# A change to a kernel

A Trainium2 kernel in raw Bass for eight cores. Each change is traced through the code before it is run; then its result is given, and at the end why.

## The inputs

From the reference program:

~~~python
D_MODEL = 1024
BATCH = 8
SEQ = 4096
DEPTH = 2
N_MIXERS = 2
D_FF = 2816
CONV_WIDTH = 31
ATTN_GROUPS = ((128, 1), (512, 4), (2048, 16))
N_GROUPS = len(ATTN_GROUPS)
HEADS_PER_GROUP = 8
HEAD_DIM = 128
QKV_COLS = N_GROUPS * 3 * HEADS_PER_GROUP * HEAD_DIM
ATTN_OUT = HEADS_PER_GROUP * HEAD_DIM
ATTN_BLOCK = 128
NORM_EPS = 1e-6
N_CONV_LAYERS = (DEPTH + N_MIXERS - 1) // N_MIXERS
N_ATTN_LAYERS = DEPTH // N_MIXERS
kernel_name = "hybrid_conformer_conv_dilated_attn_macaron"
def setup_inputs(seed: int = 0) -> dict:
    key = jax.random.key(seed)
    ks = jax.random.split(key, 16)
    nrm = lambda k, shape, scale: jax.random.normal(k, shape, jnp.float32) * scale
    return {
        "x": nrm(ks[0], (BATCH, SEQ, D_MODEL), 1.0),
        "norm_g": 1.0 + nrm(ks[1], (DEPTH, 3, D_MODEL), 0.02),
        "ffn_w_in": nrm(ks[2], (DEPTH, 2, D_MODEL, 2 * D_FF), D_MODEL ** -0.5),
        "ffn_w_out": nrm(ks[3], (DEPTH, 2, D_FF, D_MODEL), D_FF ** -0.5),
        "conv_w_pw1": nrm(ks[4], (N_CONV_LAYERS, D_MODEL, 2 * D_MODEL), D_MODEL ** -0.5),
        "conv_b_pw1": nrm(ks[5], (N_CONV_LAYERS, 2 * D_MODEL), 0.01),
        "conv_w_dw": nrm(ks[6], (N_CONV_LAYERS, CONV_WIDTH, D_MODEL), CONV_WIDTH ** -0.5),
        "conv_b_dw": nrm(ks[7], (N_CONV_LAYERS, D_MODEL), 0.01),
        "conv_norm_g": 1.0 + nrm(ks[8], (N_CONV_LAYERS, D_MODEL), 0.02),
        "conv_w_pw2": nrm(ks[9], (N_CONV_LAYERS, D_MODEL, D_MODEL), D_MODEL ** -0.5),
        "conv_b_pw2": nrm(ks[10], (N_CONV_LAYERS, D_MODEL), 0.01),
        "attn_w_qkv": nrm(ks[11], (N_ATTN_LAYERS, D_MODEL, QKV_COLS), D_MODEL ** -0.5),
        "attn_q_norm": 1.0 + nrm(ks[12], (N_ATTN_LAYERS, N_GROUPS, HEAD_DIM), 0.02),
        "attn_k_norm": 1.0 + nrm(ks[13], (N_ATTN_LAYERS, N_GROUPS, HEAD_DIM), 0.02),
        "attn_w_o": nrm(ks[14], (N_ATTN_LAYERS, ATTN_OUT, D_MODEL), ATTN_OUT ** -0.5),
    }
~~~

## The kernel

This version passes the check below. Parts that the changes do not touch are left out, as marked.

~~~python
import collections
import contextlib
import numpy as np
import concourse.bass as bass
import concourse.mybir as mybir
from concourse.bass_utils import run_bass_kernel_spmd
F32 = mybir.dt.float32
BF16 = mybir.dt.bfloat16
AF = mybir.ActivationFunctionType
ALU = mybir.AluOpType
P = 128
D = 1024
DC = 8
FF = 2816
FC = 22
T = 512
NHEAD = 8
DIL = (1, 4, 16)
# ... lines 19 to 29 left out
STQ = "act"
class Res:
    __slots__ = ("w", "r")
    def __init__(self):
        self.w = None
        self.r = {}
def mkres(n):
    return [Res() for _ in range(n)]
# ... lines 38 to 41 left out
class Prog:
    ENG = ("pe", "act", "dve", "pool", "sp")
    def __init__(self, nc):
        self.nc = nc
        self.sem = {e: nc.alloc_semaphore(name="cs_" + e) for e in self.ENG if e != "sp"}
# ... lines 47 to 51 left out
    def chan(self, name):
        c = Chan(self.nc, f"{name}_{len(self.chans)}")
        self.chans.append(c)
        return c
    def op(self, eng, fn, reads=(), writes=(), inc=True, chan=None, chain=False):
# ... lines 57 to 76 left out
        for k, (s, v) in evs.items():
            if eng != "sp" and s is self.sem[eng]:
# ... lines 79 to 83 left out
            waits.append((s, v))
# ... lines 85 to 96 left out
        self.q[eng].append((waits, fn, incs))
# ... lines 98 to 106 left out
    def barrier(self):
        evs = []
        for e in self.ENG:
            if e != "sp" and self.cnt[e] > 0:
                evs.append((self.sem[e], self.cnt[e]))
        for c in self.chans:
            if c.n > 0:
                evs.append((c.sem, c.n * 16))
        for e in self.ENG:
            waits = []
            for s, v in evs:
                if e != "sp" and s is self.sem[e]:
# ... lines 119 to 122 left out
                waits.append((s, v))
            self.q[e].append((waits, None, None))
# ... lines 125 to 147 left out
        self.res = Res()
class WStream:
    def __init__(self, K, kind, slots, plan):
        self.K = K
        self.kind = kind
# ... lines 153 to 174 left out
    def parts(self, idx):
# ... lines 176 to 179 left out
    def issue(self):
        K = self.K
        pg = K.pg
# ... lines 183 to 201 left out
        parts = self.parts(idx)
        k0, k1 = parts[self.part]
        last = self.part == len(parts) - 1
        w = 256 if self.kind == "A" else 128
        st = K.load_part(self.kind, idx, k0, k1)
# ... lines 207 to 224 left out
class Kern:
    def __init__(self, S=4096):
        self.S = S
        self.NT = S // T
        self.nc = bass.Bass("TRN2", target_bir_lowering=False, dynamic_dma_scratch_size=1024)
        self.pg = Prog(self.nc)
# ... lines 231 to 237 left out
        self.loads = collections.deque()
# ... lines 239 to 248 left out
    def srcA(self, idx):
# ... lines 250 to 257 left out
        if idx < 120:
            g, hh = divmod(idx - 96, 8)
            return self.d_qkv, g * 3072 + hh * 128, g * 3072 + 1024 + hh * 128
        g, pr = divmod(idx - 120, 4)
        c0 = g * 3072 + 2048 + pr * 256
# ... lines 263 to 276 left out
    def load_part(self, kind, idx, k0, k1):
        pg = self.pg
# ... lines 279 to 282 left out
        st, stres, ch = self.stageF[s], self.stage_res[s], self.stage_ch[s]
        if kind == "A":
            src, ca, cb = self.srcA(idx)
# ... lines 286 to 294 left out
        else:
            src, kc, c0 = self.srcB(idx)
# ... lines 297 to 300 left out
    def cast_part(self, out, s, n, sres):
        pg = self.pg
        st, stres = self.stageF[s], self.stage_res[s]
# ... lines 304 to 326 left out
        while k not in ws.done:
# ... lines 328 to 336 left out
    def preconv(self):
# ... lines 338 to 344 left out
        for kind, idx in items:
# ... lines 346 to 351 left out
            for k0 in range(0, kc, pn):
# ... lines 353 to 365 left out
                st, stres = self.stageF[s], self.stage_res[s]
                op("pool", lambda e, ob=ob, st=st, n=n: e.tensor_copy(out=ob, in_=st[:, 0:n]), reads=[stres], writes=[ores])
                yield
                op(STQ, lambda e, ob=ob, scr=scr, k0=k0, k1=k1, w=w: e.dma_start(out=scr[:, k0 * w:k1 * w], in_=ob),
# ... lines 370 to 373 left out
            conv.add(idx)
    def pump(self, n=1):
        while n > 0 and self.bg:
# ... lines 377 to 379 left out
            except StopIteration:
                self.bg.popleft()
    def pump2(self):
        if self.bg2:
            try:
                next(self.bg2[0])
            except StopIteration:
                self.bg2.popleft()
# ... lines 388 to 391 left out
    def drain(self, tag=None):
        while self.bg and (tag is None or any(t == tag for t, _ in self.bg)):
            self.pump(1)
    def bank(self):
        b = self.banks[self.bank_i % self.ring]
        self.bank_i += 1
        return b
    def sbank(self):
        self.sb_i += 1
        return self.banks[6 + self.sb_i % 2]
    def dram_in(self, name, shape, dt=F32):
        return self.nc.dram_tensor(name, list(shape), dt, kind="ExternalInput").ap()
    def build(self):
        nc, pg, S, NT = self.nc, self.pg, self.S, self.NT
        op = pg.op
        self.d_x = self.dram_in("x", [S, D])
# ... lines 408 to 414 stand in the diff
        self.d_win = [win[i] for i in range(4)]
        self.d_wout = [wout[i] for i in range(4)]
        self.d_pw1 = self.dram_in("conv_w_pw1", [D, 2 * D])
        self.d_pw2 = self.dram_in("conv_w_pw2", [D, D])
        self.d_qkv = self.dram_in("attn_w_qkv", [D, 9216])
        self.d_wo = self.dram_in("attn_w_o", [D, D])
        self.d_out = nc.dram_tensor("out", [S, D], F32, kind="ExternalOutput").ap()
        wA = nc.dram_tensor("wA", [NA, P, 2048], BF16).ap()
        wB = nc.dram_tensor("wB", [NB, P, FF], BF16).ap()
        self.wA = [wA[i] for i in range(NA)]
        self.wB = [wB[i] for i in range(NB)]
        self.wA_res = mkres(NA)
        self.wB_res = mkres(NB)
        self.xs = nc.dram_tensor("xs", [NT, P, DC * T], F32).ap()
        self.xs_res = mkres(NT)
        self.qk_s = nc.dram_tensor("qk_s", [3, 2, NHEAD, P, S], BF16).ap()
        self.v_s = nc.dram_tensor("v_s", [3, S, D], BF16).ap()
        self.ao_s = nc.dram_tensor("ao_s", [NHEAD, P, S], BF16).ap()
        dg_s = nc.dram_tensor("dg_s", [16, P, 2304], BF16).ap()
        self.dg_s = [dg_s[c] for c in range(16)]
        self.dgs_res = mkres(16)
        up_d = nc.dram_tensor("up_d", [2, DC, P, 512], BF16).ap()
        hs_d = nc.dram_tensor("hs_d", [2, DC, P, 512], BF16).ap()
        self.up_d = [[up_d[s][c] for c in range(DC)] for s in range(2)]
        self.hs_d = [[hs_d[s][c] for c in range(DC)] for s in range(2)]
        self.up_res = [mkres(DC) for _ in range(2)]
        self.hs_res = [mkres(DC) for _ in range(2)]
        self.att_res = Res()
        self.ao_res = Res()
        with contextlib.ExitStack() as top:
            sb = lambda name, shape, dt: top.enter_context(nc.sbuf_tensor(name, list(shape), dt))
            self.ps = top.enter_context(nc.psum_tensor("bank", [P, 4096], F32))
# ... lines 447 to 450 left out
            self.ident_f = sb("ident_f", [P, P], F32)
            self.ones_b = sb("ones_b", [P, P], BF16)
# ... lines 453 to 496 left out
            with contextlib.ExitStack() as es:
                self.sbp = lambda name, shape, dt: es.enter_context(nc.sbuf_tensor("p1_" + name, list(shape), dt))
# ... lines 499 to 535 left out
            with contextlib.ExitStack() as es:
                self.sbp = lambda name, shape, dt: es.enter_context(nc.sbuf_tensor("p2_" + name, list(shape), dt))
# ... lines 538 to 543 left out
            with contextlib.ExitStack() as es:
                self.sbp = lambda name, shape, dt: es.enter_context(nc.sbuf_tensor("p3_" + name, list(shape), dt))
# ... lines 546 to 578 left out
    def alloc_common(self, ns, ng, nh):
        sbp, pg = self.sbp, self.pg
        self.slotsA = [sbp(f"slotA{i}", [P, 2048], BF16) for i in range(6)]
        self.slotsB = [sbp(f"slotB{i}", [P, FF], BF16) for i in range(3)]
        self.xT = [sbp(f"xT{i}", [P, DC, T], F32) for i in range(ns)]
# ... lines 584 to 608 left out
    def alloc_phase1(self):
        sbp, pg = self.sbp, self.pg
# ... lines 611 to 613 left out
        NU = 32 * UW
# ... lines 615 to 625 left out
        q0 = 2 * NU
# ... lines 627 to 675 left out
    def fetch_x(self, s, i):
        src = self.d_x[i * T:(i + 1) * T, :].rearrange("(p b) d -> p b d", b=4)
# ... lines 678 to 686 left out
        for dc in range(DC):
# ... lines 688 to 705 left out
    def store_out(self, s, i):
        op = self.pg.op
        for tb in range(4):
# ... lines 709 to 723 left out
            dst = self.d_out[i * T:(i + 1) * T, :].rearrange("(p b) d -> b p d", b=4)[tb]
# ... lines 725 to 732 left out
    def stat_chunk(self, a, src, src_res, dc):
# ... lines 734 to 741 left out
        dst, dres = (self.accb[a], self.accb_res[a]) if dc == DC - 1 else (acc, self.acc_res[a])
        op("pool", lambda e: e.tensor_tensor(out=dst[:, :], in0=acc[:, :], in1=sq[:, :], op=ALU.add),
           reads=[self.acc_res[a], self.sq_res[k]], writes=[dres])
    def stat_close(self, a, lead=1, poly=False):
        op = self.pg.op
        for _ in range(lead):
# ... lines 748 to 761 left out
        dst, dres = self.rstd[k], self.rstd_res[k]
# ... lines 763 to 768 left out
        for dc in range(DC):
# ... lines 770 to 779 left out
        for dc in range(DC):
# ... lines 781 to 800 left out
    def ffn_out(self, gs, s, slot, sres, dc):
        op = self.pg.op
        xT, xres = self.xT[s], self.xT_res[s]
# ... lines 804 to 811 left out
    def ffn_pair(self, li, gnext, first=False):
# ... lines 813 to 824 left out
        st = [None, None]
        for s, dc in self.order(DC, 1, 2):
# ... lines 827 to 846 left out
        for dc in range(DC):
# ... lines 848 to 851 left out
    def pw1(self, s, c, slot, sres):
# ... lines 853 to 862 left out
        ui = self.ust_i % 4
# ... lines 864 to 870 left out
    def up_read(self, s, c):
# ... lines 872 to 874 left out
        src = self.up_d[s][c].rearrange("(q k) (p m) -> (k p) q m", q=4, p=4)
# ... lines 876 to 908 left out
    def conv_pair(self):
# ... lines 910 to 912 left out
        for _ in range(4):
            self.load_dg()
        st = []
# ... lines 916 to 990 left out
    def h_write(self, s, c, up):
        dst = self.hs_d[s][c].rearrange("(q k) (p m) -> (k p) q m", q=4, p=4)
# ... lines 993 to 997 left out
    def conv_out(self, s, held):
        op = self.pg.op
        h, h_res = self.h[s], self.h_res[s]
        xT, xres = self.xT[s], self.xT_res[s]
        a = self.new_stat()
        for dc in range(DC):
            if dc % 2 == 0 and s == 0:
                held.append(self.wsA.acquire())
            slot, sres = held[dc // 2]
            sv = slot[:, :].rearrange("p (a c) -> p a c", c=256)
            b = self.bank()
            self.mm8(b, sv, dc % 2, h, h_res, sres)
            op("dve", lambda e, b=b, dc=dc: e.scalar_tensor_tensor(out=xT[:, dc, :], in0=b.t[:, :], scalar=self.vcol[:, dc, 10:11],
                                                                   in1=xT[:, dc, :], op0=ALU.add, op1=ALU.add),
               reads=[b.res, xres[dc], self.c_res], writes=[xres[dc]])
            self.stat_chunk(a, xT[:, dc, :], [xres[dc]], dc)
# ... lines 1014 to 1016 left out
        self.bg.append((("norm", s), self.norm_h(a, s, s, 2, 2 if s == 0 else 1)))
    def qk_unit(self, s, i, g, hh, slot, sres):
# ... lines 1019 to 1022 left out
        bi = self.bank_i % self.ring
        bq, bk = self.bank(), self.bank()
        both = self.ps[:, bi * 512:(bi + 2) * 512]
        self.mm8(bq, sv, 0, h, h_res, sres)
        if self.pend is not None:
# ... lines 1028 to 1035 left out
        def tail():
            o0, o1 = self.banks[6], self.banks[7]
            for w, o in ((0, o0), (1, o1)):
                op("pe", lambda e, w=w, o=o: e.matmul(o.t[:, :], self.ones_b[:, :], sqh[:, w * T:(w + 1) * T], start=True, stop=True),
                   reads=[sqr, self.c_res], writes=[o.res], inc=(w == 1))
            op("act", lambda e: e.activation(out=r2, in_=self.ps[:, 3072:4096], func=AF.Ln, bias=self.epsc[:, 1:2]),
               reads=[o0.res, o1.res, self.c_res], writes=[r2r])
            op("act", lambda e: e.activation(out=r2, in_=r2, func=AF.Exp, scale=-0.5), reads=[r2r], writes=[r2r])
            qi = self.qst_i % 3
            self.qst_i += 1
            for w, b in ((0, bq), (1, bk)):
# ... lines 1047 to 1056 stand in the diff
                op("dve", lambda e, ov=ov, iv=iv, rv=rv, col=col: e.scalar_tensor_tensor(
                    out=ov, in0=iv, scalar=self.qkcol[:, col:col + 1], in1=rv, op0=ALU.mult, op1=ALU.mult),
                   reads=[b.res, r2r, self.c_res], writes=[self.qst_res[qi]])
            dst = self.qk_s[g, :, hh, :, i * T:(i + 1) * T].rearrange("w e t -> e w t")
            self.put_store(lambda: op(
                "sp", lambda e: e.dma_start(out=dst, in_=self.qst[qi].rearrange("e (w t) -> e w t", w=2)),
                reads=[self.qst_res[qi]], chan=self.qst_ch[qi]))
        self.pend = tail
    def put_store(self, f):
        while self.qstores:
            self.qstores.pop(0)()
        self.qstores.append(f)
    def qk_flush(self):
        if self.pend is not None:
            self.pend()
            self.pend = None
    def v_unit(self, h, h_res, i, g, pr, slot, sres):
# ... lines 1074 to 1082 left out
        for t2 in range(2):
            b = self.bank()
            for q in range(2):
                tb = t2 * 2 + q
                for dc in range(DC):
                    op("pe", lambda e, b=b, dc=dc, tb=tb, q=q: e.matmul(
                        b.t[:, q * 256:(q + 1) * 256], rows(dc, tb), sv[:, dc, :],
                        start=(dc == 0), stop=(dc == DC - 1)),
                       reads=[sres, h_res[dc]], writes=[b.res], inc=(dc == DC - 1 and q == 1))
            outv = self.vst[k][:, t2 * 2:t2 * 2 + 2, :]
            inv = b.t[:, :].rearrange("p (q c) -> p q c", c=256)
            op("dve", lambda e, outv=outv, inv=inv: e.tensor_copy(out=outv, in_=inv), reads=[b.res], writes=[self.vst_res[k]])
            self.qk_flush()
        c0 = pr * 256
        def store():
            if g == 2:
                for p in range(4):
                    dst = self.v_s[2].rearrange("(b p i a) c -> p i a b c", b=4, p=4, i=self.NT)[p][i][:, :, c0:c0 + 256]
                    op("sp", lambda e, p=p, dst=dst: e.dma_start(out=dst, in_=self.vst[k][32 * p:32 * p + 32, :, :]),
                       reads=[self.vst_res[k]], chan=self.vst_ch[k], chain=(p > 0))
                return
# ... lines 1104 to 1110 stand in the diff
        self.active = "A"
        held = {}
        units = [(0, g, hh) for g in range(3) for hh in range(NHEAD)] + [(1, g, pr) for g in range(3) for pr in range(4)]
        nxt = i + 2 < self.NT
        n = len(units)
        seq = [(s, k) for s, k in self.order(n, 3) if not (s == 1 and k >= n - NDEF)]
        ha, hb, hc = self.hsel
        owed = 0
        for s, k in seq:
            if k == 0:
                self.drain(("norm", s))
# ... lines 1122 to 1124 left out
            kind, g, u = units[k]
            if k == 12 and nxt:
                self.fetch_x(s, i + 2 + s)
            if kind == 0:
# ... lines 1129 to 1131 left out
            if s == 1:
                self.wsA.release()
                if k == n - NDEF - 1:
                    for _ in range(owed):
                        self.wsA.release()
                    owed = -1
            elif k >= n - NDEF:
# ... lines 1139 to 1142 left out
            if kind == 1 and u == 0 and g == 0 and nxt:
                self.bg.append((("load", s), self.load_x(s, i + 2 + s)))
                if s == 1:
                    self.bg.append((("norm", 0), self.norm_x(0, hc)))
            self.tick(1 if kind == 1 else 0)
        if nxt:
            self.drain()
            self.bg.append((("norm", 1), self.norm_x(1, ha)))
# ... lines 1151 to 1154 left out
        for kind, g, u in units[n - NDEF:]:
            self.defer.append(lambda g=g, u=u: late(g, u))
# ... lines 1157 to 1159 left out
        if not nxt:
            while self.defer:
                self.defer.popleft()()
                self.tick()
        while self.qstores:
            self.qstores.pop(0)()
    def load_a(self, i):
        op = self.pg.op
        s, k = i % 3, i % 2
        op("sp", lambda e: e.dma_start(out=self.xT[s][:, :, :].rearrange("p a t -> p (a t)"), in_=self.xs[i]),
           reads=[self.xs_res[i]], writes=self.xT_res[s], chan=self.ch_xin[s])
        op("sp", lambda e: e.dma_start(out=self.aot[k][:, :, :],
                                       in_=self.ao_s[:, :, i * T:(i + 1) * T].rearrange("h e t -> e h t")),
           reads=[self.ao_res], writes=[self.aot_res[k]], chan=self.ch_ao[k])
# ... lines 1174 to 1176 left out
    def wo(self, i):
        op = self.pg.op
        s, k = i % 3, i % 2
        self.drain(("load", i))
        self.active = "B"
        xT, xres = self.xT[s], self.xT_res[s]
        a = self.new_stat()
        for dc in range(DC):
            slot, sres = self.wsB.acquire()
            sv = slot[:, 0:DC * 128].rearrange("p (a c) -> p a c", c=128)
            b = self.bank()
            for hh in range(NHEAD):
# ... lines 1189 to 1369 stand in the diff
    j = np.arange(P)[:, None]
# ... lines 1371 to 1377 stand in the diff
    for p in range(4):
        rows = slice(p, P, 4)
        tab = np.zeros((32, 32, LAG, 4), np.float32)
        for l in range(LAG):
            for s in range(4):
                lag = 4 * l + s - p
                if 0 <= lag < CW:
                    tab[:, :, l, s] = w_dw[CW - 1 - lag].reshape(32, 32).T
        cst[rows, 0:1152] = tab.reshape(32, 1152)
        cst[rows, 1152:1184] = b_dw.reshape(32, 32).T
        cst[rows, 1184:1216] = norm_g.reshape(32, 32).T
        cst[rows, 1216:1248] = np.eye(32, dtype=np.float32)
        cst[rows, 1248 + p:1376:4] = 1.0
    return cst
def make_in_maps(inputs, n_cores=8, S=4096):
    f = lambda a: np.ascontiguousarray(np.asarray(a, dtype=np.float32))
    ident, mask = host_consts()
    vrow = np.concatenate([
# ... lines 1396 to 1400 left out
    ], axis=0)
    qkn = np.concatenate([f(inputs["attn_q_norm"]).reshape(3, 128), f(inputs["attn_k_norm"]).reshape(3, 128)], axis=0)
    shared = {
        "convtab": conv_table(f(inputs["conv_w_dw"]).reshape(CW, D), f(inputs["conv_b_dw"]).reshape(D), f(inputs["conv_norm_g"]).reshape(D)),
        "vrow": f(vrow), "qkn": f(qkn), "ident": ident, "maskneg": mask,
# ... lines 1406 to 1414 left out
    for c in range(n_cores):
        m = dict(shared)
        m["x"] = np.ascontiguousarray(x[c, :S])
        maps.append(m)
# ... lines 1419 to 1424 left out
    res = run_bass_kernel_spmd(k.nc, maps, core_ids=list(range(8)))
    out = np.stack([np.asarray(r["out"], dtype=np.float32) for r in res.results], axis=0)
    return out
~~~

## The check

Each version is built for the chip and then run in the instruction-level simulator with its race detector on. The run must end, and the outputs must be finite and agree with the reference within bounds. A version can fail by a data race, a semaphore race, a deadlock, NaN or inf, wrong values, a read of memory that it has not written, or a refusal by the build. The simulator fills memory that was never written with NaN and refuses most reads of bytes that still belong to an earlier tile.

## Change 1, to the kernel above

~~~diff
--- before.py
+++ after.py
@@ -408,7 +408,7 @@
         d_vrow = self.dram_in("vrow", [NVR, D])
         d_qkn = self.dram_in("qkn", [6, 128])
         d_ident = self.dram_in("ident", [P, P])
-        self.d_mask = self.dram_in("maskneg", [P, 256])
+        self.d_mask = self.dram_in("maskneg", [P, 1024])
         self.d_ctab = self.dram_in("convtab", [P, 1376])
         win = self.dram_in("ffn_w_in", [4, D, 2 * FF])
         wout = self.dram_in("ffn_w_out", [4, FF, D])
@@ -1047,10 +1047,10 @@
                 col = w * 3 + g
                 ov, iv, rv = self.qst[qi][:, w * T:(w + 1) * T], b.t[:, :], r2[:, w * T:(w + 1) * T]
                 if g == 2:
-                    ov = ov.rearrange("x (b n) -> x n b", b=4)
-                    iv = iv.rearrange("x (n b) -> x n b", b=4)
-                    rv = rv.rearrange("x (n b) -> x n b", b=4)
-                elif g == 0:
+                    ov = ov.rearrange("x (b n) -> x b n", b=4)
+                    iv = iv.rearrange("x (n b) -> x b n", b=4)
+                    rv = rv.rearrange("x (n b) -> x b n", b=4)
+                elif g == 0 and w == 1:
                     ov = ov.rearrange("x (m p) -> x p m", p=4)
                     iv = iv.rearrange("x (p m) -> x p m", p=4)
                     rv = rv.rearrange("x (p m) -> x p m", p=4)
@@ -1104,7 +1104,7 @@
             if g == 0:
                 dst = self.v_s[0, i * T:(i + 1) * T, c0:c0 + 256].rearrange("(m p) c -> m p c", p=4)
             else:
-                dst = self.v_s[1].rearrange("(p i m) c -> i m p c", p=4, i=self.NT)[i][:, :, c0:c0 + 256]
+                dst = self.v_s[1, i * T:(i + 1) * T, c0:c0 + 256].rearrange("(p m) c -> m p c", p=4)
             op("sp", lambda e: e.dma_start(out=dst, in_=self.vst[k]), reads=[self.vst_res[k]], chan=self.vst_ch[k])
         self.put_store(store)
     def qkv_pair(self, i):
@@ -1189,181 +1189,255 @@
                 op("pe", lambda e, b=b, sv=sv, hh=hh: e.matmul(b.t[:, :], sv[:, hh, :], self.aot[k][:, hh, :],
                                                                start=(hh == 0), stop=(hh == NHEAD - 1)),
                    reads=[sres, self.aot_res[k]], writes=[b.res], inc=(hh == NHEAD - 1))
-            op("dve", lambda e, b=b, dc=dc: e.tensor_tensor(out=xT[:, dc, :], in0=b.t[:, :], in1=xT[:, dc, :], op=ALU.add),
+            xv = xT[:, dc, :].rearrange("x (p a b) -> x p a b", p=4, a=32)
+            bv = b.t[:, :].rearrange("x (b p a) -> x p a b", b=4, p=4)
+            op("dve", lambda e, xv=xv, bv=bv: e.tensor_tensor(out=xv, in0=bv, in1=xv, op=ALU.add),
                reads=[b.res, xres[dc]], writes=[xres[dc]])
             self.stat_chunk(a, xT[:, dc, :], [xres[dc]], dc)
             self.wsB.release()
             self.tick()
         self.bg.appendleft((("norm", s), self.norm_h(a, s, k, 5, 2)))
     def attention(self):
-        nc, pg, S = self.nc, self.pg, self.S
+        pg, S, NT = self.pg, self.S, self.NT
         op = pg.op
         sbp = self.sbp
+        NB4 = 4
+        NBLK = S // 128
+        CC = S // 4
+        SC = float(np.sqrt(128.0))
         self.ident_b = sbp("ident_b", [P, P], BF16)
-        self.mask_b = sbp("mask_b", [P, 256], BF16)
-        maskf = sbp("maskf", [P, 256], F32)
+        mask_b = sbp("mask_b", [P, 2, 512], BF16)
+        maskf = sbp("maskf", [P, 1024], F32)
         r_m = Res()
+        kraw = sbp("kraw", [P, S], BF16)
+        kraw_res = mkres(4)
+        ch_kr = [pg.chan(f"kraw{c}") for c in range(4)]
+        qs = [sbp(f"qs{i}", [P, S], BF16) for i in range(NB4)]
+        ks = [sbp(f"ks{i}", [P, S], BF16) for i in range(NB4)]
+        vs = [sbp(f"vs{i}", [P, NBLK, P], BF16) for i in range(NB4)]
+        q_res = [mkres(4) for _ in range(NB4)]
+        k_res = [mkres(4) for _ in range(NB4)]
+        v_res = [mkres(4) for _ in range(NB4)]
+        ch_q = [[pg.chan(f"qs{i}_{c}") for c in range(4)] for i in range(NB4)]
+        ch_k = [[pg.chan(f"ks{i}_{c}") for c in range(4)] for i in range(NB4)]
+        ch_v = [[pg.chan(f"vs{i}_{c}") for c in range(4)] for i in range(NB4)]
+        Pt = [sbp(f"Pt{g}", [P, 12, 256], BF16) for g in range(3)]
+        Pt_res = [mkres(12) for _ in range(3)]
+        oacc = sbp("oacc", [P, S], F32)
+        lacc = sbp("lacc", [P, S], F32)
+        oacc_res, lacc_res = mkres(NT), mkres(NT)
+        ot = [sbp(f"ot{i}", [P, T], F32) for i in range(3)]
+        lt = [sbp(f"lt{i}", [P, T], F32) for i in range(3)]
+        aost = [sbp(f"aost{i}", [P, T], BF16) for i in range(3)]
+        ot_res, lt_res, aost_res = mkres(3), mkres(3), mkres(3)
+        ch_ao = [pg.chan(f"aost{i}") for i in range(3)]
+        GO = (2, 0, 1)
+        def load(j, c):
+            if j >= 3 * NHEAD:
+                return
+            hh, g = j // 3, GO[j % 3]
+            bi = j % NB4
+            cs = slice(c * CC, (c + 1) * CC)
+            if g == 2:
+                op("sp", lambda e: e.dma_start(out=kraw[:, cs], in_=self.qk_s[g, 1, hh][:, cs]),
+                   reads=[self.att_res], writes=[kraw_res[c]], chan=ch_kr[c])
+                if c == 3:
+                    for k in range(4):
+                        op("pool", lambda e, k=k: e.tensor_copy(
+                            out=ks[bi][:, :].rearrange("p (r i a) -> p r i a", r=16, i=NT)[:, :, 2 * k:2 * k + 2, :],
+                            in_=kraw[:, k * CC:(k + 1) * CC].rearrange("p (i r a) -> p r i a", r=16, i=2)),
+                           reads=[kraw_res[k]], writes=k_res[bi])
+            else:
+                op("sp", lambda e: e.dma_start(out=ks[bi][:, cs], in_=self.qk_s[g, 1, hh][:, cs]),
+                   reads=[self.att_res], writes=[k_res[bi][c]], chan=ch_k[bi][c])
+            op("sp", lambda e: e.dma_start(out=qs[bi][:, cs], in_=self.qk_s[g, 0, hh][:, cs]),
+               reads=[self.att_res], writes=[q_res[bi][c]], chan=ch_q[bi][c])
+            src = self.v_s[g, cs, hh * 128:(hh + 1) * 128].rearrange("(kb p) e -> p kb e", p=P)
+            op("sp", lambda e: e.dma_start(out=vs[bi][:, c * 8:c * 8 + 8, :], in_=src),
+               reads=[self.att_res], writes=[v_res[bi][c]], chan=ch_v[bi][c])
+        for j in range(NB4):
+            for c in range(4):
+                load(j, c)
         op("sp", lambda e: e.dma_start(out=maskf[:, :], in_=self.d_mask), writes=[r_m], chan=pg.chan("mask"))
-        op("pool", lambda e: e.tensor_copy(out=self.ident_b[:, :], in_=self.ident_f[:, :]), reads=[self.c_res], writes=[self.c_res])
-        op("pool", lambda e: e.tensor_copy(out=self.mask_b[:, :], in_=maskf[:, :]), reads=[r_m], writes=[self.c_res])
-        NBLK = S // 128
-        kraw = sbp("kraw", [P, S], BF16)
-        kraw_res = Res()
-        ch_kr = pg.chan("kraw")
-        NBUF = 3
-        qs = [sbp(f"qs{i}", [P, S], BF16) for i in range(NBUF)]
-        ks = [sbp(f"ks{i}", [P, S], BF16) for i in range(NBUF)]
-        vs = [sbp(f"vs{i}", [P, NBLK, P], BF16) for i in range(NBUF)]
-        qs_res, ks_res, vs_res = mkres(NBUF), mkres(NBUF), mkres(NBUF)
-        ch_q = [pg.chan(f"qs{i}") for i in range(NBUF)]
-        ch_k = [pg.chan(f"ks{i}") for i in range(NBUF)]
-        ch_v = [pg.chan(f"vs{i}") for i in range(NBUF)]
-        Pt = sbp("Pt", [P, NBLK, 256], BF16)
-        Pt_res = mkres(NBLK)
-        oaccs = [sbp(f"oacc{i}", [P, S], F32) for i in range(2)]
-        laccs = [sbp(f"lacc{i}", [P, S], F32) for i in range(2)]
-        oacc_ress, lacc_ress = mkres(2), mkres(2)
-        pend_ao = None
-        aost = sbp("aost", [P, S], BF16)
-        aost_res = Res()
-        ch_ao = pg.chan("aost")
-        SC = float(np.sqrt(128.0))
-        iters = [(hh, g) for hh in range(NHEAD) for g in range(3)]
-        def loads(it):
-            hh, g = iters[it]
-            d = DIL[g]
-            nb = (S // d) // 128
-            bi = it % NBUF
-            op("sp", lambda e, bi=bi, g=g, hh=hh: e.dma_start(out=qs[bi][:, :], in_=self.qk_s[g, 0, hh]),
-               reads=[self.att_res], writes=[qs_res[bi]], chan=ch_q[bi])
-            if g < 2:
-                op("sp", lambda e, bi=bi, g=g, hh=hh: e.dma_start(out=ks[bi][:, :], in_=self.qk_s[g, 1, hh]),
-                   reads=[self.att_res], writes=[ks_res[bi]], chan=ch_k[bi])
+        op("dve", lambda e: e.tensor_copy(out=self.ident_b[:, :], in_=self.ident_f[:, :]), reads=[self.c_res], writes=[self.c_res])
+        op("dve", lambda e: e.tensor_copy(out=mask_b[:, :, :].rearrange("x k c -> x (k c)"), in_=maskf[:, :]),
+           reads=[r_m], writes=[self.c_res])
+        def close(b, kind, parts, cols, dst, res):
+            for n, (lhs, rhs, out, rd) in enumerate(parts):
+                op("pe", lambda e, lhs=lhs, rhs=rhs, out=out, n=n: e.matmul(out, lhs, rhs, start=(n == 0), stop=False),
+                   reads=rd, writes=[b.res], inc=False)
+            if cols is None:
+                mv = mask_b[:, kind, 0:512].rearrange("x (k two c) -> x k two c", k=2, two=2)[:, :, 0, :]
+                bv = b.t[:, 0:256].rearrange("x (k c) -> x k c", k=2)
             else:
-                op("sp", lambda e, g=g, hh=hh: e.dma_start(out=kraw[:, :], in_=self.qk_s[g, 1, hh]),
-                   reads=[self.att_res], writes=[kraw_res], chan=ch_kr)
-                op("pool", lambda e, bi=bi: e.tensor_copy(out=ks[bi][:, :].rearrange("p (r i a) -> p r i a", r=16, i=self.NT),
-                                                          in_=kraw[:, :].rearrange("p (i r a) -> p r i a", r=16, i=self.NT)),
-                   reads=[kraw_res], writes=[ks_res[bi]])
-            for r in range(d):
-                src = self.v_s[g, r * nb * 128:(r + 1) * nb * 128, hh * 128:(hh + 1) * 128].rearrange("(kb p) e -> p kb e", p=P)
-                op("sp", lambda e, bi=bi, src=src, r=r, nb=nb: e.dma_start(out=vs[bi][:, r * nb:(r + 1) * nb, :], in_=src),
-                   reads=[self.att_res], writes=[vs_res[bi]], chan=ch_v[bi], chain=(r > 0))
-        def block(t, g, r, n, nq):
-            if g == 0:
-                return t[:, n * 128:(n + nq) * 128]
-            if g == 1:
-                return t[:, n * T:(n + nq) * T].rearrange("x (j c) -> x j c", j=nq)[:, :, r * 128:r * 128 + 128]
-            return t[:, n * 4 * T:(n + nq) * 4 * T].rearrange("x (j c) -> x j c", j=4 * nq)[:, :, r * 32:r * 32 + 32]
-        def accum(t, g, r, n0, nn):
-            if g == 0:
-                i = n0 // 4
-                return t[:, i * T:(i + 1) * T].rearrange("x (p m) -> x p m", p=4)
-            if g == 1:
-                return t[:, n0 * T:(n0 + nn) * T].rearrange("x (n c) -> x n c", n=nn)[:, :, r * 128:r * 128 + 128]
-            b, p = divmod(r, 4)
-            return t[:, :].rearrange("x (n p a b) -> x n p a b", p=4, a=32, b=4)[:, :, p, :, b]
-        def bview(bt, g, nn):
-            if g == 0:
-                return bt[:, :].rearrange("x (m p) -> x p m", p=4)
-            if g == 1:
-                return bt[:, 0:nn * 128].rearrange("x (n c) -> x n c", n=nn)
-            return bt[:, 0:nn * 128].rearrange("x (n a) -> x n a", a=32)
-        loads(0)
-        loads(1)
-        it = 0
-        for hh in range(NHEAD):
-            oacc, lacc = oaccs[hh % 2], laccs[hh % 2]
-            oacc_res, lacc_res = oacc_ress[hh % 2], lacc_ress[hh % 2]
-            for g in range(3):
-                d = DIL[g]
-                L = S // d
-                nb = L // 128
-                bi = it % NBUF
-                if it + 2 < len(iters):
-                    loads(it + 2)
-                it += 1
-                def scores(r, n0):
-                    for kb in range(n0, min(n0 + 4, nb)):
-                        nq = 2 if kb < nb - 1 else 1
-                        blk = r * nb + kb
-                        b = self.bank()
-                        kap = ks[bi][:, blk * 128:(blk + 1) * 128] if g == 2 else block(ks[bi], g, r, kb, 1)
-                        qap = block(qs[bi], g, r, kb, nq)
-                        op("pe", lambda e, b=b, kap=kap, qap=qap, nq=nq: e.matmul(b.t[:, 0:128 * nq], kap, qap, start=True, stop=False),
-                           reads=[ks_res[bi], qs_res[bi]], writes=[b.res], inc=False)
-                        op("pe", lambda e, b=b, nq=nq: e.matmul(b.t[:, 0:128 * nq], self.ident_b[:, :], self.mask_b[:, 0:128 * nq],
-                                                                start=False, stop=True),
-                           reads=[self.c_res], writes=[b.res])
-                        op("act", lambda e, b=b, blk=blk, nq=nq: e.activation(out=Pt[:, blk, 0:128 * nq], in_=b.t[:, 0:128 * nq],
-                                                                             func=AF.Exp, scale=SC),
-                           reads=[b.res], writes=[Pt_res[blk]])
-                def pv(r, n0):
-                    nn = min(4, nb - n0)
-                    bo, bl = self.bank(), self.bank()
-                    blk0 = r * nb + n0
-                    for n in range(n0, n0 + nn):
-                        blk = r * nb + n
-                        o = bo.t[:, (n - n0) * 128:(n - n0 + 1) * 128]
-                        last = (n == n0 + nn - 1)
-                        if n > 0:
-                            op("pe", lambda e, o=o, bi=bi, blk=blk: e.matmul(o, vs[bi][:, blk - 1, :], Pt[:, blk - 1, 128:256],
-                                                                             start=True, stop=False),
-                               reads=[vs_res[bi], Pt_res[blk - 1]], writes=[bo.res], inc=False)
-                        op("pe", lambda e, o=o, bi=bi, blk=blk, n=n: e.matmul(o, vs[bi][:, blk, :], Pt[:, blk, 0:128],
-                                                                              start=(n == 0), stop=True),
-                           reads=[vs_res[bi], Pt_res[blk]], writes=[bo.res], inc=last)
-                    if n0 == 0:
-                        op("pe", lambda e, bl=bl, blk0=blk0: e.matmul(bl.t[:, 0:128], self.ones_b[:, :], Pt[:, blk0, 0:128],
-                                                                      start=True, stop=True),
-                           reads=[Pt_res[blk0], self.c_res], writes=[bl.res], inc=(nn == 1))
-                        if nn > 1:
-                            op("pe", lambda e, bl=bl, blk0=blk0, nn=nn: e.matmul(bl.t[:, 128:nn * 128], self.ones_b[:, :],
-                                                                                 Pt[:, blk0 + 1:blk0 + nn, 0:128], start=True, stop=False),
-                               reads=[Pt_res[blk0 + q] for q in range(1, nn)], writes=[bl.res], inc=False)
-                            op("pe", lambda e, bl=bl, blk0=blk0, nn=nn: e.matmul(bl.t[:, 128:nn * 128], self.ones_b[:, :],
-                                                                                 Pt[:, blk0:blk0 + nn - 1, 128:256], start=False, stop=True),
-                               reads=[Pt_res[blk0 + q] for q in range(0, nn - 1)], writes=[bl.res])
+                mv, bv = mask_b[:, kind, 0:cols], b.t[:, 0:cols]
+            op("pe", lambda e: e.matmul(bv, self.ident_b[:, :], mv, start=False, stop=True), reads=[self.c_res], writes=[b.res])
+            op("act", lambda e: e.activation(out=dst, in_=bv, func=AF.Exp, scale=SC), reads=[b.res], writes=res)
+        def scores_g(hh, u, z):
+            bi = (3 * hh) % NB4
+            for s in range(2):
+                r = 2 * u + s
+                b = self.bank()
+                qv = qs[bi][:, :].rearrange("x (j c) -> x j c", j=NT)[:, :, r * 32:r * 32 + 32]
+                kv = [ks[bi][:, (2 * r + kb) * 128:(2 * r + kb + 1) * 128] for kb in range(2)]
+                rd = k_res[bi] + q_res[bi]
+                parts = [(kv[0], qv, b.t[:, 0:256].rearrange("x (j c) -> x j c", j=NT), rd),
+                         (kv[1], qv[:, NT // 2:, :], b.t[:, 256:384].rearrange("x (j c) -> x j c", j=NT // 2), rd)]
+                sl = z * 4 + 2 * s
+                close(b, 0, parts, 384, Pt[2][:, sl:sl + 2, :].rearrange("x k c -> x (k c)")[:, 0:384], Pt_res[2][sl:sl + 2])
+        def pv_g(hh, u, z):
+            bi = (3 * hh) % NB4
+            bo, bl = self.bank(), self.bank()
+            pt, pr = Pt[2], Pt_res[2]
+            mm = []
+            for s in range(2):
+                blk, sl = 4 * u + 2 * s, z * 4 + 2 * s
+                o = bo.t[:, s * 256:(s + 1) * 256]
+                mm.append((o[:, 0:128], vs[bi][:, blk, :], pt[:, sl, 0:128], [pr[sl]]))
+                mm.append((o[:, 128:256], vs[bi][:, blk, :], pt[:, sl, 128:256], [pr[sl]]))
+                mm.append((o[:, 128:256], vs[bi][:, blk + 1, :], pt[:, sl + 1, 0:128], [pr[sl + 1]]))
+            ml = [(bl.t[:, :].rearrange("x (k c) -> x k c", k=4), pt[:, z * 4:z * 4 + 4, 0:128], pr[z * 4:z * 4 + 4]),
+                  (bl.t[:, :].rearrange("x (s k c) -> x s k c", s=2, k=2)[:, :, 1, :],
+                   pt[:, z * 4:z * 4 + 4, :].rearrange("x (s k) c -> x s k c", k=2)[:, :, 0, 128:256], pr[z * 4:z * 4 + 4])]
+            accum(bo, mm, [v_res[bi][u // 2]])
+            accum(bl, [(o, self.ones_b[:, :], r, rd) for o, r, rd in ml], [self.c_res])
+            ov = oacc[:, :].rearrange("x (n r a) -> x n r a", n=NT, r=16)[:, :, 2 * u:2 * u + 2, :]
+            lv = lacc[:, :].rearrange("x (n r a) -> x n r a", n=NT, r=16)[:, :, 2 * u:2 * u + 2, :]
+            bov = bo.t[:, :].rearrange("x (s n a) -> x n s a", s=2, n=NT)
+            blv = bl.t[:, :].rearrange("x (s n a) -> x n s a", s=2, n=NT)
+            op("dve", lambda e: e.tensor_copy(out=ov, in_=bov), reads=[bo.res], writes=oacc_res)
+            if u % 2:
+                op("act", lambda e: e.activation(out=lv, in_=blv, func=AF.Identity), reads=[bl.res], writes=lacc_res)
+            else:
+                op("dve", lambda e: e.tensor_copy(out=lv, in_=blv), reads=[bl.res], writes=lacc_res)
+        def accum(b, mm, rd):
+            for n, (o, lhs, rhs, rr) in enumerate(mm):
+                op("pe", lambda e, o=o, lhs=lhs, rhs=rhs, n=n: e.matmul(o, lhs, rhs, start=(n == 0), stop=(n == len(mm) - 1)),
+                   reads=list(rr) + rd, writes=[b.res], inc=(n == len(mm) - 1))
+        def scores_t(hh, i):
+            b0, b1 = (3 * hh + 1) % NB4, (3 * hh + 2) % NB4
+            z = (i % 3) * 4
+            last = i == NT - 1
+            cn = (min(i + 1, NT - 1)) // 2
+            q0 = qs[b0][:, i * T:(i + 1) * T].rearrange("x (p n m) -> x n p m", p=4, n=4)
+            rd0 = [k_res[b0][i // 2], q_res[b0][i // 2], q_res[b0][cn]]
+            rd1 = [k_res[b1][i // 2], q_res[b1][i // 2], q_res[b1][cn]]
+            for jj in range(2):
+                b = self.bank()
+                parts = []
+                cols = 512
+                for n in (2 * jj, 2 * jj + 1):
+                    kb = 4 * i + n
+                    kv = ks[b0][:, kb * 128:(kb + 1) * 128]
+                    c0 = (n - 2 * jj) * 256
+                    if n < 3:
+                        parts.append((kv, q0[:, n:n + 2], b.t[:, c0:c0 + 256].rearrange("x (n p m) -> x n p m", n=2, p=4), rd0))
+                        continue
+                    parts.append((kv, q0[:, 3], b.t[:, c0:c0 + 128].rearrange("x (p m) -> x p m", p=4), rd0))
+                    if last:
+                        cols = 384
                     else:
-                        op("pe", lambda e, bl=bl, blk0=blk0, nn=nn: e.matmul(bl.t[:, 0:nn * 128], self.ones_b[:, :],
-                                                                             Pt[:, blk0:blk0 + nn, 0:128], start=True, stop=False),
-                           reads=[Pt_res[blk0 + q] for q in range(nn)], writes=[bl.res], inc=False)
-                        op("pe", lambda e, bl=bl, blk0=blk0, nn=nn: e.matmul(bl.t[:, 0:nn * 128], self.ones_b[:, :],
-                                                                             Pt[:, blk0 - 1:blk0 + nn - 1, 128:256], start=False, stop=True),
-                           reads=[Pt_res[blk0 - 1 + q] for q in range(nn)], writes=[bl.res])
-                    ov = accum(oacc, g, r, n0, nn)
-                    lv = accum(lacc, g, r, n0, nn)
-                    bov = bview(bo.t, g, nn)
-                    blv = bview(bl.t, g, nn)
-                    if g == 0:
-                        op("dve", lambda e, ov=ov, bov=bov: e.tensor_copy(out=ov, in_=bov),
-                           reads=[bo.res], writes=[oacc_res])
-                        op("act", lambda e, lv=lv, blv=blv: e.activation(out=lv, in_=blv, func=AF.Identity),
-                           reads=[bl.res], writes=[lacc_res])
-                    else:
-                        op("dve", lambda e, ov=ov, bov=bov: e.tensor_tensor(out=ov, in0=bov, in1=ov, op=ALU.add),
-                           reads=[bo.res, oacc_res], writes=[oacc_res])
-                        op("dve", lambda e, lv=lv, blv=blv: e.tensor_tensor(out=lv, in0=blv, in1=lv, op=ALU.add),
-                           reads=[bl.res, lacc_res], writes=[lacc_res])
-                units = [(r, n0) for r in range(d) for n0 in range(0, nb, 4)]
-                scores(*units[0])
-                for ui, u in enumerate(units):
-                    if ui + 1 < len(units):
-                        scores(*units[ui + 1])
-                    pv(*u)
-                if g == 0 and pend_ao is not None:
-                    pend_ao()
-                    pend_ao = None
-            def fin(hh=hh, oacc=oacc, lacc=lacc, oacc_res=oacc_res, lacc_res=lacc_res):
-                op("act", lambda e: e.activation(out=lacc[:, :], in_=lacc[:, :], func=AF.Ln), reads=[lacc_res], writes=[lacc_res])
-                op("act", lambda e: e.activation(out=lacc[:, :], in_=lacc[:, :], func=AF.Exp, scale=-1.0),
-                   reads=[lacc_res], writes=[lacc_res])
-                op("dve", lambda e: e.tensor_tensor(out=aost[:, :], in0=oacc[:, :], in1=lacc[:, :], op=ALU.mult),
-                   reads=[oacc_res, lacc_res], writes=[aost_res])
-                op(STQ, lambda e: e.dma_start(out=self.ao_s[hh], in_=aost[:, :]),
-                   reads=[aost_res], writes=[self.ao_res], chan=ch_ao)
-            pend_ao = fin
-        pend_ao()
+                        q1 = qs[b0][:, (i + 1) * T:(i + 2) * T].rearrange("x (p n m) -> x n p m", p=4, n=4)
+                        parts.append((kv, q1[:, 0], b.t[:, c0 + 128:c0 + 256].rearrange("x (p m) -> x p m", p=4), rd0))
+                sl = z + 2 * jj
+                close(b, 1, parts, cols, Pt[0][:, sl:sl + 2, :].rearrange("x k c -> x (k c)")[:, 0:cols], Pt_res[0][sl:sl + 2])
+            for jj in range(2):
+                b = self.bank()
+                parts = []
+                for p in (2 * jj, 2 * jj + 1):
+                    kv = ks[b1][:, i * T + p * 128:i * T + (p + 1) * 128]
+                    qv = qs[b1][:, :].rearrange("x (j c) -> x j c", j=NT)[:, i:i + (1 if last else 2), p * 128:(p + 1) * 128]
+                    w = 128 if last else 256
+                    c0 = (p - 2 * jj) * w
+                    parts.append((kv, qv, b.t[:, c0:c0 + w].rearrange("x (j c) -> x j c", c=128), rd1))
+                sl = z + 2 * jj
+                if last:
+                    close(b, 0, parts, None, Pt[1][:, sl:sl + 2, 0:128], Pt_res[1][sl:sl + 2])
+                else:
+                    close(b, 0, parts, 512, Pt[1][:, sl:sl + 2, :].rearrange("x k c -> x (k c)"), Pt_res[1][sl:sl + 2])
+        def pv_t(hh, i):
+            b0, b1 = (3 * hh + 1) % NB4, (3 * hh + 2) % NB4
+            bo, bl = self.bank(), self.bank()
+            z, y = (i % 3) * 4, ((i - 1) % 3) * 4
+            c, cp = i // 2, max(i - 1, 0) // 2
+            ov = bo.t[:, :].rearrange("x (p n m) -> x n p m", p=4, n=4)
+            lv = bl.t[:, :].rearrange("x (p n m) -> x n p m", p=4, n=4)
+            P0, P1, R0, R1 = Pt[0], Pt[1], Pt_res[0], Pt_res[1]
+            pm = lambda v: v.rearrange("x (p m) -> x p m", p=4)
+            npm = lambda v: v.rearrange("x n (p m) -> x n p m", p=4)
+            mm = []
+            for n in range(4):
+                kb = 4 * i + n
+                if kb > 0:
+                    sl = z + n - 1 if n else y + 3
+                    mm.append((ov[:, n], vs[b0][:, kb - 1, :], pm(P0[:, sl, 128:256]), [R0[sl]]))
+                mm.append((ov[:, n], vs[b0][:, kb, :], pm(P0[:, z + n, 0:128]), [R0[z + n]]))
+            for p in range(4):
+                o = bo.t[:, p * 128:(p + 1) * 128]
+                if i > 0:
+                    mm.append((o, vs[b1][:, 4 * (i - 1) + p, :], P1[:, y + p, 128:256], [R1[y + p]]))
+                mm.append((o, vs[b1][:, 4 * i + p, :], P1[:, z + p, 0:128], [R1[z + p]]))
+            accum(bo, mm, [v_res[b0][c], v_res[b0][cp], v_res[b1][c], v_res[b1][cp]])
+            ml = [(lv, npm(P0[:, z:z + 4, 0:128]), R0[z:z + 4])]
+            if i > 0 and z > 0:
+                ml.append((lv, npm(P0[:, z - 1:z + 3, 128:256]), R0[z - 1:z + 3]))
+            else:
+                ml.append((lv[:, 1:4], npm(P0[:, z:z + 3, 128:256]), R0[z:z + 3]))
+                if i > 0:
+                    ml.append((lv[:, 0], pm(P0[:, y + 3, 128:256]), [R0[y + 3]]))
+            b4 = bl.t[:, :].rearrange("x (k c) -> x k c", k=4)
+            ml.append((b4, P1[:, z:z + 4, 0:128], R1[z:z + 4]))
+            if i > 0:
+                ml.append((b4, P1[:, y:y + 4, 128:256], R1[y:y + 4]))
+            accum(bl, [(o, self.ones_b[:, :], r, rd) for o, r, rd in ml], [self.c_res])
+            k = i % 3
+            by = lambda t: t.rearrange("x (p a b) -> x b p a", p=4, a=32)
+            st = lambda t: t.rearrange("x (b p a) -> x b p a", b=4, p=4)
+            cs = slice(i * T, (i + 1) * T)
+            op("dve", lambda e: e.tensor_tensor(out=st(lt[k][:, :]), in0=by(bl.t[:, :]), in1=st(lacc[:, cs]), op=ALU.add),
+               reads=[bl.res, lacc_res[i]], writes=[lt_res[k]])
+            op("dve", lambda e: e.tensor_tensor(out=st(ot[k][:, :]), in0=by(bo.t[:, :]), in1=st(oacc[:, cs]), op=ALU.add),
+               reads=[bo.res, oacc_res[i]], writes=[ot_res[k]])
+            def fin():
+                op("act", lambda e: e.activation(out=lt[k][:, :], in_=lt[k][:, :], func=AF.Ln), reads=[lt_res[k]], writes=[lt_res[k]])
+                op("act", lambda e: e.activation(out=lt[k][:, :], in_=lt[k][:, :], func=AF.Exp, scale=-1.0),
+                   reads=[lt_res[k]], writes=[lt_res[k]])
+                op("pool", lambda e: e.tensor_tensor(out=aost[k][:, :], in0=ot[k][:, :], in1=lt[k][:, :], op=ALU.mult),
+                   reads=[ot_res[k], lt_res[k]], writes=[aost_res[k]])
+            def put():
+                op("sp", lambda e: e.dma_start(out=self.ao_s[hh][:, cs], in_=aost[k][:, :]), reads=[aost_res[k]], chan=ch_ao[k])
+            fins.append(fin)
+            puts.append(put)
+        fins, puts = collections.deque(), collections.deque()
+        units = [(hh, kind, u) for hh in range(NHEAD) for kind in "gt" for u in range(8)]
+        def scores(n):
+            hh, kind, u = units[n]
+            if kind == "g":
+                scores_g(hh, u, n % 3)
+            else:
+                scores_t(hh, u)
+        scores(0)
+        for n, (hh, kind, u) in enumerate(units):
+            if n + 1 < len(units):
+                scores(n + 1)
+            if fins:
+                fins.popleft()()
+            if kind == "g":
+                pv_g(hh, u, n % 3)
+                if u == 7:
+                    for c in range(4):
+                        load(3 * hh + 4, c)
+            else:
+                pv_t(hh, u)
+                for c in ((u - 2) // 2,) if u in (2, 4, 6) else (3,) if u == 7 else ():
+                    load(3 * hh + 5, c)
+                    load(3 * hh + 6, c)
+            if len(puts) > 2 or (puts and kind == "g"):
+                puts.popleft()()
+        while fins:
+            fins.popleft()()
+        while puts:
+            puts.popleft()()
 _CACHE = {}
 def host_consts():
     ident = np.eye(P, dtype=np.float32)
@@ -1371,7 +1445,9 @@
     i = np.arange(P)[None, :]
     cur = np.where(i >= j, 0.0, NEG)
     prev = np.where(j >= i, 0.0, NEG)
-    mask = np.concatenate([cur, prev], axis=1).astype(np.float32)
+    perm = [4 * m + p for p in range(4) for m in range(32)]
+    nat = [cur, prev, cur, prev]
+    mask = np.concatenate(nat + [h[:, perm] for h in nat], axis=1).astype(np.float32)
     return ident, mask
 def conv_table(w_dw, b_dw, norm_g):
     cst = np.zeros((P, 1376), np.float32)
~~~

### Trace

1. Hunks in order.
 - `d_mask` becomes [P, 1024].
 - q/k eviction: g == 2 is iterated b-major. For g == 0 only k (`w == 1`) is reordered, so q keeps tile layout.
 - The v store for g == 1 goes to rows `i*T:(i+1)*T` of `v_s[1]`.
 - `wo` adds through permuted views.
 - `attention`: new `mask_b`, four q/k/v slots split into four chunks, three `Pt` tiles of 12 slots, one `oacc`/`lacc`, and three `ot`/`lt`/`aost`. There are 56 channels against 12. `ao_s` is stored per tile with no `writes=[self.ao_res]`.
 - `host_consts`: mask is eight 128-column blocks.

2. Layout of a tile. The old g == 0 copy sends column p*128+m to 4m+p, so column p*128+m is token 4m+p. With m = 4a+b the token is 16a+4b+p. For g == 2, `ov` "(b n)" against `iv` "(n b)" puts column 4n+b at b*128+n, n = 32p+a, which is (4b+p)*32+a. Both the old and new iteration orders give that same mapping.

3. Does g == 0 q match its mask? `q0` is "(p n m) -> n p m": column p*128+32n+m', token 128n+4m'+p. Block n therefore holds its own 128 tokens in order (p, m'). `perm = [4 * m + p for p in range(4) for m in range(32)]` is that order, placed in kind 1. Keys are natural. For n = 0, 1, 2 the queries are blocks n, n+1, masks cur, prev. For n = 3 they are block 3 and `q1[:, 0]`. At i = 7 `cols = 384`: cur, prev, cur. Consistent.

4. g == 1: v block 4i+p holds residue p of tile i, since the `vst` index is p. K is at i*T+p*128, queries come from tiles i and i+1, kind 0 gives cur, prev. On the last tile w = 128, and the "(k two c)" view with `[:, :, 0, :]` selects cur, cur, filling b.t[0:256]. All columns of `bv` were written by parts.

5. g == 2: `ks` is "(r i a)"; the four pool copies take kraw k*1024.. as i = 2, landing at tiles 2k, 2k+1. `scores_g` reads key blocks 2r and 2r+1; 256 queries for the first, 128 (tiles 4..7) for the second, mask cur, prev, cur. `pv_g` uses v blocks 4u+2s and +1, and `v_s[2]` is "(b p i a)", so residue r starts at block 2r = 4u+2s. `v_res[bi][u // 2]` is blocks 4u..4u+3 in chunks of 8: u = 7 gives 28..31, chunk 3.

6. PSUM bits. Is one `start` per bank enough? The Trainium skill's PSUM page says a first_mm clears the whole 2 KiB bank over the written quadrants, later writes overwrite where the bit is clear and add where set, and a strided output sets only its columns. In `pv_t` i = 0, `ov[:, 0]` starts; `ov[:, 1]` first gets key block 0 with start False and overwrites, then key block 1 adds. After n = 3 all 512 columns are set, so g == 1 adds. In `bl` the first matmul covers all 512. In `close` disjoint parts overwrite, and the mask adds. In `pv_g`, 128:256 is overwritten by block 0, then block 1 adds. No group in the bank has a second start.

7. `Pt` slots. i = 0: z = 0, no previous. i = 1: z = 4, y = 0, `z - 1` = 3 is tile 0 slot 3. i = 3: z = 0, y = 8, so the separate branch reads slot 11. i = 7: z = 4, y = 0. `scores(n+1)` uses (i+1)%3, distinct from i and i-1. The unwritten second half of slot z+3 at i = 7 is not read: `P0[:, z - 1:z + 3, 128:256]` stops before it. For g the second half of odd slots is skipped by k = 0. No read finds unwritten bytes.

8. Buffer turns. Initial j = 0..3. Head 0 uses slots 0 (g2), 1, 2. After `pv_g` u = 7, j = 4 goes to slot 0. During t, j = 5 goes to slot 1 and j = 6 to slot 2, chunks 0..3 at u = 2, 4, 6, 7. After `pv_t(2)`, tile 3 needs v blocks 11 (g0) and 8..11 (g1), chunk 1; chunk 0 is finished. At n = 15 `scores(16)` needs j = 3, issued at the start. Head 1 t needs j = 4, 5, whose last chunk was queued at u = 7 of head 0. Last head: `if j >= 3 * NHEAD: return`. Every read names its chunks, with `cn` covering tile i+1. Each wait refers to an operation created earlier, so no cycle can form.

9. kraw and pool copies. DMA c writes `kraw_res[c]`, copy k reads `kraw_res[k]` and writes all of `k_res[bi]`, taking the PE readers as waits. Copies run at c == 3, after all scores on that slot. The next kraw DMA waits for the copy's read. Each channel has a single transfer in flight through this chain, so counts cannot mix.

10. `oacc`, `lacc`. `pv_g` writes "(n r a)", in-tile order (b, p, a); `by` maps PSUM column p*128+4a+b to b, p, a, and `st` matches. `lacc` alternates DVE (even u) and ACT (odd u), all writing `lacc_res`. Does tile 0 see both writers? ACT at u = 7 waits on DVE's write of u = 6 as the previous writer, so `reads=[..., lacc_res[i]]` on the last writer covers them. The bodies deciding same-engine waits are left out. The result in `ao_s` is (b, p, a), and `wo` reads "(b p a) -> x p a b" into "(p a b)": aligned.

11. Deferred work. `fin(i)` is issued in iteration i+1, `put(i)` at i+2 when `len(puts) > 2`. `aost[k]` is rewritten by fin(i+3), recorded after put(i). After tile 7 two puts remain; the next g units issue them, after fin 7 at unit g0. At the end both deques drain.

12. `ao_s` stores record no write, while `load_a` reads `ao_res`. Is there an order? The qk and v stores likewise record no write of `att_res`. Phase 3 reuses phase 2 SBUF addresses through an `ExitStack`, which needs a join; `barrier` waits on every channel's `c.n * 16`. The call's line is left out, so this order is inferred.

13. Legality. All views have at most three free dims. Pool touches only SBUF in `fin` and copies. DVE takes one PSUM input. `ident_b` and `mask_b` are written before `scores(0)` with `c_res`. Mask host width 8*128 = 1024 matches.

14. Space: new phase total 179456 bytes per partition against 173824, 5632 more, over a base that is left out; the full total cannot be formed. Semaphores grow by 44 toward the 256 on the core, of which some are reserved; base also left out.

15. Nothing traced leads to a fault. The riskiest new access is phase 3's read of `ao_s`, closed only by the join in `barrier`; next are the bank-wide single starts, closed by `start=(n == 0)` coming first on each bank. A pass is the forecast, with residual doubt on left-out joins and totals.

Verdict before the run: it passes the check (chance of passing: 83 in 100).

### Result

The version passed the check. It also gave the right result on a Trainium2 chip.

## Why change 1 passed

A near version failed with a data race:

~~~text
RaceCondition: Single-core race (core 0)
WRITE(p2_ks2) without proper synchronization with prior op READ(p2_ks2) which is PE instruction #23603, but this WRITE is only synchronized with PE instructions through #23591.
Prior Instruction I-46922 :  PE Matmult out=[dt.float32@bank_set+1024:[[4096, 128], [1, 256]]] in=[dt.bfloat16@p2_qs2_set+2048:[[4096, 128], [512, 2], [1, 128]], dt.bfloat16@p2_ks2_set+2048:[[4096, 128], [1, 128]]] start_tensor_calc=True stop_tensor_calc=False tile_size=(128, 128) tile_position=(0, 0) 
[cut]
~~~

From that version to this one:

~~~diff
--- before.py
+++ after.py
@@ -1242,8 +1242,10 @@
                 op("sp", lambda e: e.dma_start(out=kraw[:, cs], in_=self.qk_s[g, 1, hh][:, cs]),
                    reads=[self.att_res], writes=[kraw_res[c]], chan=ch_kr[c])
-                op("pool", lambda e: e.tensor_copy(
-                    out=ks[bi][:, :].rearrange("p (r i a) -> p r i a", r=16, i=NT)[:, :, 2 * c:2 * c + 2, :],
-                    in_=kraw[:, cs].rearrange("p (i r a) -> p r i a", r=16, i=2)),
-                   reads=[kraw_res[c]], writes=[k_res[bi][c]])
+                if c == 3:
+                    for k in range(4):
+                        op("pool", lambda e, k=k: e.tensor_copy(
+                            out=ks[bi][:, :].rearrange("p (r i a) -> p r i a", r=16, i=NT)[:, :, 2 * k:2 * k + 2, :],
+                            in_=kraw[:, k * CC:(k + 1) * CC].rearrange("p (i r a) -> p r i a", r=16, i=2)),
+                           reads=[kraw_res[k]], writes=k_res[bi])
             else:
                 op("sp", lambda e: e.dma_start(out=ks[bi][:, cs], in_=self.qk_s[g, 1, hh][:, cs]),
~~~

The easiest place to break is the g == 2 key copy. Its output view, `"p (r i a) -> p r i a"` with tiles `2 * k:2 * k + 2`, touches two runs of 32 columns in each of the 16 residues. One copy therefore reaches all four 1024-column chunks of `ks[bi]`.

The load of j = 3hh+6 has g == 2 and goes to slot (3hh+2) % 4, the `b1` slot that `scores_t` is still reading. Calls with c = 0, 1, 2 come after u = 2, 4, 6. At c = 0 and 1 the `scores_t` calls of tiles 4 to 7 and of tiles 6 and 7 are still to be issued; at c = 2 even that of tile 7 has been.

The near version copied at each c and declared only `k_res[bi][c]`, so it waited for the readers of one chunk. The message names a WRITE of `p2_ks2` against a PE read of it, synchronized only through #23591 while the read is #23603. Slot 2 is `b1` of head 0. The printed operand, two 128-column query pieces 512 apart, fits the g == 1 matmul. If +2048 counts elements, the tile is 4. Counting back from #23603 over the seven g == 0 matmuls of `scores_t` for tile 4 and the four `bl` matmuls of `pv_t` for tile 2, #23591 is the last `bo` matmul of tile 2. The chunk 0 load of `vs` waits for that one before the queue reaches the `kraw` load of c = 0, so the copy is likely that of c = 0, which the PE had overtaken: the read of tile 4 names chunk 2 and does not wait for it.

Here `if c == 3` delays all four copies to u = 7, after every `scores_t` of the head, and `writes=k_res[bi]` makes each copy wait for the readers of all four chunks. The rule, that a declared resource must cover the bytes written, comes from the code and the message.

The trace in hindsight. Step 9 decided it: "Copies run at c == 3, after all scores on that slot", with `writes` covering all of `k_res[bi]`. Step 5 gave the placement, and step 8 the turn of slot 2 to j = 6. The trace ranked the phase 3 read of `ao_s` as riskiest; the near run shows the key copy was the sharper place, though the trace had closed it. Steps 10, 12 and 14 rested on left-out lines: same-engine waits, the call of `barrier`, and the base of space and semaphores. The passed check settles them for this build in the simulator. The separate right result on a chip agrees, but one run does not prove every ordering.

To carry over. When loads are split into chunks with one resource each, check that every operation that permutes data into the buffer declares all the chunks its strided output touches, and that it is issued after the last read of the old contents.
